# Two transformer layers: gated linear attention, then latent attention, each with FFN

A Trainium2 kernel in Tile, and a series of changes to it. Each change is traced through the code, then its result is given.

The kernel runs a gated linear attention layer and a multi-head latent attention layer, each followed by a gated convolutional FFN, over 512 latent and 256 context tokens held as eight 128-row chunks. Most products split their operands into a rounded high part and a low part and add three matmuls in PSUM (`mm3`). `weave` interleaves generators by their relative progress, so projections, attention cores and modulation work are emitted side by side for TensorE, VectorE, ScalarE and GpSimd. Tiles come from tagged pools with a fixed number of buffers. Data dependencies and slot releases, tracked per tile, order the engines.

## The inputs

The reference program's inputs, by name, type and shape:

~~~text
x: float32 [1, 512, 1024]
c: float32 [1, 1024]
ctx: float32 [1, 256, 1024]
c_ctx: float32 [1024]
w_ada: float32 [2, 1024, 6144]
b_ada: float32 [2, 6144]
norm_mix: float32 [2, 1024]
norm_ffn: float32 [2, 1024]
gla_w_in: float32 [1, 1024, 3072]
gla_gate_w1: float32 [1, 2, 1024, 16]
gla_gate_w2: float32 [1, 2, 16, 512]
gla_gate_b: float32 [1, 2, 512]
gla_out_norm: float32 [1, 256]
gla_w_out: float32 [1, 1024, 1024]
mla_w_down: float32 [1, 1024, 704]
mla_q_lora_norm: float32 [1, 384]
mla_kv_lora_norm: float32 [1, 256]
mla_w_uq: float32 [1, 384, 1536]
mla_w_ukv: float32 [1, 256, 2048]
mla_q_norm: float32 [1, 192]
mla_k_norm: float32 [1, 192]
mla_w_out: float32 [1, 1024, 1024]
ffn_w_up: float32 [2, 1024, 5632]
ffn_conv_w: float32 [2, 3, 5632]
ffn_conv_b: float32 [2, 5632]
ffn_w_down: float32 [2, 2816, 1024]
~~~

## The kernel

This version passes the check below. Parts that the changes do not touch are left out, as marked.

~~~python
import heapq
import math
from contextlib import ExitStack, contextmanager
import concourse.bass as bass
import concourse.tile as tile
from concourse import mybir
F32 = mybir.dt.float32
F32R = mybir.dt.float32r
BF16 = mybir.dt.bfloat16
I32 = mybir.dt.int32
AF = mybir.ActivationFunctionType
ALU = mybir.AluOpType
AX = mybir.AxisListType
PSUM = bass.MemoryType.PSUM
DRAM = bass.MemoryType.DRAM
P = 128
D = 1024
KT = 8
L = 512
C = 256
T = L + C
EPS = 1e-6
NF = 22
GROUPS = ((0, 2), (2, 4), (6, 4), (10, 4), (14, 4), (18, 4))
LAT = (0, L)
CTX = (L, T)
V_NM = (0, 16)
V_NF = (8, 24)
V_BADA = (32, 80)
V_GB = 128
V_ON = 136
V_QL = 138
V_KVL = 141
V_QN = 143
V_KN = 144
V_CW = 145
V_CB = V_CW + 2 * 3 * 44
V_C = V_CB + 2 * 44
NV = V_C + 16
K_ID = 0
K_DIAG2 = 128
K_UP = 256
NK = 384
MOD_PE = (1, 2, 4)
MOD_POOL = (
# ... lines 46 to 48 left out
MOD_STAGE = (0, 1, 2)
START_LOADS = ("m0", "m1", "w0", "w1", "w2", "m3", "m2", "m5", "m4", "ctx", "w3", "m7", "m6")
COND_AFTER = (3, 7)
CTX_NORM = 5
CTX_LAG = 5
def weave(*streams):
    live = [[g, total, sum(start)] for g, total, *start in streams]
    while live:
        s = min(live, key=lambda x: x[2])
        try:
            step = next(s[0])
            s[2] += step[0] if isinstance(step, tuple) else step / s[1]
        except StopIteration:
            live.remove(s)
def paced(units):
    for g, total in units:
        left = 1.0
        for cost in g:
            left -= cost / total
            yield (cost / total,)
        yield (left,)
def seq(*gens):
    for g in gens:
        yield from g
def run_all(g):
    for _ in g:
        pass
class Later:
    ENGINES = ("tensor", "vector", "scalar", "gpsimd", "sync")
# ... lines 78 to 94 left out
        def __init__(self, later, name):
            self.later, self.name = later, name
        def __getattr__(self, op):
            return lambda *args, **kw: self.later.record(self.name, op, args, kw)
    @contextmanager
    def tile_pool(self, **kw):
        with self.tc.tile_pool(**kw) as pool:
            yield pool
            self.flush()
# ... lines 104 to 155 left out
    def flush(self):
# ... lines 157 to 185 left out
        def release(i):
            heapq.heappush(queue[ops[i][0]], (ready[i], i))
# ... lines 188 to 191 left out
        while any(queue.values()) or any(heap.values()):
# ... lines 193 to 204 left out
            for j in needs[i]:
                ready[j] = max(ready[j], end[i] + self.after.get((e, ops[j][0]), 0.0))
                left[j] -= 1
                if not left[j]:
                    release(j)
        assert len(plan) == count, "instructions wait for each other"
        for name, l in users.items():
            self.done[name] = max(end[i] for i in l)
# ... lines 213 to 219 left out
class Net:
# ... lines 221 to 253 left out
    def ffn_order(gi):
        f0, gs = GROUPS[gi]
        ups = [("up", i) for i in range(f0, f0 + gs)]
        downs = [("down", *GROUPS[gi - 1], c) for c in range(GROUPS[gi - 1][1])] if gi else []
        if gi == len(GROUPS) - 1:
            order = [ups[0], downs[0], ups[1], downs[1], *ups[2:], *downs[2:]]
        else:
            order = []
            for j in range(max(len(ups), len(downs))):
                order += ups[j : j + 1] + downs[j : j + 1]
        return order
# ... lines 265 to 277 left out
    def ahead(self, n):
        while len(self.wgot) < n and self.wnext < len(self.wsrc):
            k = self.wsrc[self.wnext]
            self.wnext += 1
            self.wgot.append((k, self.weight(k, *self.source(k), self.hold.get(k))))
    def get(self, key, ahead=2):
        self.ahead(ahead + 1)
        k, w = self.wgot.pop(0)
        assert k == key, (k, key)
        return w
    def split(self, hi, lo, src):
        nc = self.nc
        nc.scalar.copy(hi, src)
        nc.vector.tensor_tensor(lo, src, hi.bitcast(F32), op=ALU.subtract)
    def weight(self, key, src, shape, pool=None):
# ... lines 293 to 298 left out
        def tile(t):
            if pool is None:
                return self.W.tile([P, 1024], F32R, tag="w" + t, name="w" + t)
            self.held += 1
            return pool.tile([P, 1024], F32R, name=f"keep_{t}{self.held}")
# ... lines 304 to 311 left out
    def stage(self, name="ws"):
        return self.WS.tile([P, 1024], F32, tag="ws", name=name)
    def mm3(self, out, wh, wl, xh, xl, first, last):
        mm = self.nc.tensor.matmul
        mm(out, wh, xh, start=first, stop=False)
        mm(out, wh, xl, start=False, stop=False)
        mm(out, wl, xh, start=False, stop=last)
    def mm2(self, out, w, n, xh, xl, first, last):
        mm = self.nc.tensor.matmul
        if not last:
# ... lines 322 to 325 left out
    def G(self, name):
        return self.ps.tile([P, self.wide], F32, tag="G", name=name, bufs=self.banks["G"])
    def m(self, name, tag="m"):
        return self.ps.tile([P, 512], F32, tag=tag, name=name, bufs=self.banks[tag])
    @contextmanager
    def phase(self, name, wide=1024, **banks):
        self.wide = wide
        with self.tc.tile_pool(name="ps" + name, bufs=1, space=PSUM, reuse_waits="tile") as self.ps:
            self.banks = banks
            yield
    def lin(self, w, H, segs, done, nk=KT, k0=0, cols=None):
        G = self.G("G")
        for lo, hi in segs:
            for k in range(nk):
                ks = slice(k * P, (k + 1) * P) if cols is None else cols(k)
                x, y = H[0][k0 + k][:, lo:hi], H[1][k0 + k][:, lo:hi]
                self.mm3(G[:, lo:hi], w[0][:, ks], w[1][:, ks], x, y, k == 0, k == nk - 1)
                if k % 2 or k == nk - 1:
                    yield 6 * (hi - lo) / 2400.0
        done(G)
# ... lines 346 to 364 left out
    def ada_bias(self, layer, chunk, conds):
        nc = self.nc
        for c in conds:
            m = self.mod[layer][:, c, chunk * 8 : chunk * 8 + 8]
            b = V_BADA[layer] + chunk * 8
            nc.vector.tensor_tensor(m, m, self.vec[:, b : b + 8], op=ALU.add)
    def ada_chunk(self, layer, ch, conds=(0, 1)):
        for nt in range(8):
            self.ada(layer, ch, nt, conds)
            yield 1.0
        self.ada_bias(layer, ch, conds)
    def gain(self, layer, which, conds):
        nc = self.nc
        v = (V_NM, V_NF)[which][layer]
        out = self.const.tile([P, 2, KT], F32, name=f"gain{layer}{which}", tag=f"gain{layer}{which}")
        ch = 1 + 3 * which
        for c in conds:
            nc.vector.scalar_tensor_tensor(
                out[:, c], self.mod[layer][:, c, ch * 8 : ch * 8 + 8], 1.0, self.vec[:, v : v + 8], op0=ALU.add, op1=ALU.mult
            )
        return out
# ... lines 386 to 395 left out
    def token_rstd(self, pool, acc, nt):
        ps = self.colsum(acc, nt, "ssq")
        r = pool.tile([P, 8], F32, tag="nr", name="nr", bufs=2)
# ... lines 399 to 404 left out
    def sumsq(self, pool, acc, x, first, n, bufs=1):
        nc = self.nc
        if first:
            nc.scalar.activation(acc[:, :n], x, AF.Square)
        else:
            sq = pool.tile([P, L], F32, tag="nsq", name="nsq", bufs=bufs)
            nc.scalar.activation(sq[:, :n], x, AF.Square)
            nc.vector.tensor_tensor(acc[:, :n], acc[:, :n], sq[:, :n], op=ALU.add)
    def new_H(self):
        return [[self.H.tile([P, T], F32R, tag=t, name=t) for _ in range(KT)] for t in ("hh", "hl")]
    def modulate(self, y, x, g, rb, shift, h, l):
        nc = self.nc
        nc.vector.scalar_tensor_tensor(y, x, g, rb, op0=ALU.mult, op1=ALU.mult)
        nc.scalar.activation(h, y, AF.Identity, bias=shift)
        nc.vector.scalar_tensor_tensor(l, y, shift, h.bitcast(F32), op0=ALU.add, op1=ALU.subtract)
    def norm_seg(self, pool, X, layer, which, cond, seg, g, H):
        nc = self.nc
        lo, hi = seg
        n = hi - lo
        acc = pool.tile([P, L], F32, tag="nacc", name="nacc", bufs=1)
        for k in range(KT):
            self.sumsq(pool, acc, X[k][:, lo:hi], k == 0, n)
        r = self.token_rstd(pool, acc, n // P)
        rows = self.m("rows")
        self.spread(rows, r, n // P)
        rb = pool.tile([P, L], F32, tag="nrb", name="nrb", bufs=1)
        nc.scalar.copy(rb[:, :n], rows[:, :n])
        for k in range(KT):
            y = pool.tile([P, L], F32, tag="ny", name="ny", bufs=2)
            sh = self.mod[layer][:, cond, 3 * which * 8 + k : 3 * which * 8 + k + 1]
            self.modulate(y[:, :n], X[k][:, lo:hi], g[:, cond, k : k + 1], rb[:, :n], sh, H[0][k][:, lo:hi], H[1][k][:, lo:hi])
    def setup(self, ctx):
        tc, nc, a = self.tc, self.nc, self.a
        self.const = ctx.enter_context(tc.tile_pool(name="const", bufs=1))
        self.W = ctx.enter_context(tc.tile_pool(name="W", bufs=3))
        self.WS = ctx.enter_context(tc.tile_pool(name="ws", bufs=3))
        self.dram = ctx.enter_context(tc.tile_pool(name="dram", bufs=1, space=DRAM))
        cst = self.const
        self.vec = cst.tile([P, NV], F32, name="vec")
        self.kon = cst.tile([P, NK], F32, name="kon")
        self.mod = [cst.tile([P, 2, 48], F32, name=f"mod{i}") for i in range(2)]
        self.ones = cst.tile([P, P], F32, name="ones")
        self.mhalf = cst.tile([P, 16], F32, name="mhalf")
        nc.vector.memset(self.ones, 1.0)
        nc.vector.memset(self.mhalf, -0.5)
        self.ident = self.kon[:, K_ID : K_ID + P]
    def start(self, st):
# ... lines 452 to 457 left out
        X = [st.tile([P, T], F32, name=f"x{k}") for k in range(KT)]
# ... lines 459 to 462 left out
        def load(k, lo, hi):
            nc.sync.dma_start(X[k][:, lo:hi], a["xT"][:, k, lo:hi])
        def load_ada(k):
            src = a["wadk"] if k in MOD_PE else a["wada"][0]
            wa[k] = {}
            for ch in (1, 0):
                wa[k][ch] = self.stage("wa0") if k in MOD_STAGE else st.tile([P, D], F32, tag="wa", name="wa0", bufs=8)
                nc.sync.dma_start(wa[k][ch], src[ch * 8 + k])
        def load_first(pair):
            ws.append(st.tile([P, 2, n], F32, tag="firsts", name="firsts", bufs=3))
            nc.sync.dma_start(ws[-1], a["wfirst"][pair])
# ... lines 474 to 484 left out
        cT = st.tile([P, KT, 2], F32, name="cT")
        nc.scalar.activation(cT.rearrange("p k c -> p (k c)"), self.vec[:, V_C : V_C + 16], AF.Silu)
        acc = st.tile([P, T], F32, name="sacc")
        rb = st.tile([P, T], F32, name="rb")
        gain = st.tile([P, 2, KT], F32, name="gain00")
        G = []
# ... lines 491 to 494 left out
        def squares(k, lo, hi):
            self.sumsq(st, acc[:, lo:hi], X[k][:, lo:hi], k == 0, hi - lo, 4)
# ... lines 497 to 502 left out
        def dots(k, c):
            m, b = self.mod[0], V_BADA[0] + k
            if k in MOD_PE:
# ... lines 506 to 512 left out
                row = st.tile([2, 2 * P], F32, tag="row", name="row", bufs=1)
# ... lines 514 to 522 left out
            else:
                for ch in (1, 0):
                    prod = st.tile([P, D], F32, tag="prod", name="prod", bufs=1) if (k, ch, c) in MOD_POOL else None
# ... lines 526 to 531 left out
        H = self.new_H()
# ... lines 533 to 545 left out
        def split_first(k):
            if k < 6:
                w = [self.W.tile([P, 1024], F32R, tag=t, name=t)[:, : 2 * n].rearrange("p (k n) -> p k n", k=2) for t in ("wh", "wl")]
            else:
                w = [st.tile([P, 2, n], F32R, name=f"first{t}{k}") for t in "hl"]
# ... lines 551 to 581 left out
    def gla(self, og_stack):
# ... lines 583 to 585 left out
        st = stp.enter_context(tc.tile_pool(name="start", bufs=1))
# ... lines 587 to 589 left out
        ogp = og_stack.enter_context(tc.tile_pool(name="og", bufs=1, side="right", reuse_waits="tile"))
        with ExitStack() as ctx:
            g = self.g = ctx.enter_context(tc.tile_pool(name="gla", bufs=1, reuse_waits="tile"))
            w2s = self.stage("w2s").rearrange("p (d f) -> p d f", d=2)
            nc.sync.dma_start(w2s, a["gw2"])
            self.keep = g.tile([P, T + 1], BF16, tag="keep", name="keep")
            nc.vector.memset(self.keep, 1.0)
            nc.vector.memset(self.keep[:, ::P], 0.0)
            w2 = self.w2 = g.tile([P, 2, 512], F32R, tag="w2", name="w2")
            nc.scalar.copy(w2, w2s)
            nc.vector.tensor_tensor(w2[32:64], w2s[32:64], w2[32:64].bitcast(F32), op=ALU.subtract)
            U = self.U = g.tile([P, T], F32R, tag="U", name="U")
            for c, (lo, hi) in enumerate((LAT, CTX)):
                n = hi - lo
                nc.scalar.copy(U[:, lo:hi], mu[c][:, :n])
                nc.vector.tensor_tensor(U[64:96, lo:hi], mu[c][64:96, :n], U[64:96, lo:hi].bitcast(F32), op=ALU.subtract)
            hs = [dict() for _ in range(4)]
            og = [ogp.tile([P, 2, T], F32, tag=f"og{h}", name=f"og{h}") for h in range(4)]
            self.take_q(hs[0], Gq)
            self.take_k(hs[0], Gk)
            for c, (lo, hi) in enumerate((LAT, CTX)):
                nc.scalar.activation(og[0][:, 0, lo:hi], mr[c][:, : hi - lo], AF.Silu)
            hs[0]["gated"] = {0}
            run_all(self.gates(hs[0], 0))
            run_all(self.values(hs[0], 0))
            weave(
                (seq(self.gate_out(hs[0], 0, (1,), og[0]), self.proj(hs[1], 1)), 39.0),
                (self.core(hs[0], 0, og[0]), 18.0),
                (self.ada_chunk(0, 2), 8.0),
            )
            weave(
                (seq(self.gate_out(hs[1], 1, (0, 1), og[1]), self.proj(hs[2], 2)), 47.0),
                (self.core(hs[1], 1, og[1]), 18.0),
                (self.ada_chunk(0, 4), 8.0),
            )
            weave(
                (seq(self.gate_out(hs[2], 2, (0, 1), og[2]), self.proj(hs[3], 3)), 47.0),
                (self.core(hs[2], 2, og[2]), 18.0),
                (self.ada_chunk(0, 3), 8.0),
            )
            weave(
                (seq(self.gate_out(hs[3], 3, (0, 1), og[3]), self.out_first(og)), 28.0),
                (self.core(hs[3], 3, og[3]), 18.0),
                (self.ada_chunk(0, 5), 8.0),
            )
            run_all(self.out_first_end(og))
    def take_q(self, s, G):
        s["q"] = self.g.tile([P, T], F32, tag="q", name="q", bufs=1)
        self.nc.scalar.activation(s["q"], G[:, :T], AF.Copy, scale=1.0 / math.sqrt(128.0))
    def take_k(self, s, G):
        s["k"] = self.g.tile([P, T], F32, tag="k", name="k", bufs=1)
        self.nc.scalar.copy(s["k"], G[:, :T])
    def proj(self, s, hd):
        yield from self.lin(self.get(("win", hd)), self.Hc, (LAT, CTX), lambda G: self.take_q(s, G))
        yield from self.lin(self.get(("win", 4 + hd)), self.Hc, (LAT, CTX), lambda G: self.take_k(s, G))
        yield from self.gates(s, hd)
        yield from self.values(s, hd)
    def gate_out(self, s, hd, tiles, out):
        def take(i, G):
            self.nc.scalar.activation(out[:, i], G[:, :T], AF.Silu)
            s.setdefault("gated", set()).add(i)
        for i in tiles:
            yield from self.lin(self.get(("win", 16 + 2 * hd + i)), self.Hc, (LAT, CTX), lambda G, i=i: take(i, G))
    def gates(self, s, hd):
        nc, g = self.nc, self.g
        s["Q"], s["K"], s["CF"] = [], [], []
        for d in range(2):
            G = self.G("Gz")
            for lo, hi in (LAT, CTX):
                nc.tensor.matmul(G[:, lo:hi], self.w2[:, d, hd * P : (hd + 1) * P], self.U[:, lo:hi], start=True, stop=True)
            yield 0.3
            gb = self.vec[:, V_GB + d * 4 + hd : V_GB + d * 4 + hd + 1]
            t1 = g.tile([P, T], F32, tag="t1", name="t1", bufs=1)
            gg = Qd = g.tile([P, T], F32, tag=f"Q{d}", name=f"Q{d}", bufs=2)
            nc.scalar.activation(t1, G[:, :T], AF.Abs, bias=gb)
            nc.vector.tensor_scalar(gg, G[:, :T], gb, 0.0, op0=ALU.add, op1=ALU.min)
            nc.scalar.preload_act_table_set("natural_log_exp_and_others")
            nc.scalar.activation(t1, t1, AF.Exp, scale=-1.0)
            nc.scalar.activation(t1, t1, AF.Ln, bias=1.0)
            nc.vector.tensor_tensor(gg, gg, t1, op=ALU.subtract)
            B = g.tile([P, 6, P], F32, tag=f"K{d}", name=f"K{d}", bufs=1)
            Bf = B.rearrange("p b t -> p (b t)")
            if d == 0:
                nc.vector.tensor_tensor_scan(Bf, self.keep[:, :T], gg, 0.0, op0=ALU.mult, op1=ALU.add)
            else:
                nc.vector.tensor_tensor_scan(Bf[:, ::-1], self.keep[:, T:0:-1], gg[:, ::-1], 0.0, op0=ALU.mult, op1=ALU.add)
            mid = B[:, :, 63 if d == 0 else 64]
            tot = B[:, :, 127 if d == 0 else 0]
            cf = g.tile([P, 6], F32, tag=f"cf{d}", name=f"cf{d}", bufs=2)
            nc.vector.tensor_tensor(cf, tot, mid, op=ALU.subtract)
            if d == 0:
                nc.vector.tensor_tensor(cf[:, 4:5], cf[:, 4:5], mid[:, 5:6], op=ALU.add)
                nc.vector.tensor_tensor(cf[:, 5:6], cf[:, 5:6], mid[:, 0:1], op=ALU.add)
                nc.vector.tensor_tensor(cf[:, 0:3], cf[:, 0:3], mid[:, 1:4], op=ALU.add)
            else:
                nc.vector.tensor_tensor(cf[:, 1:6], cf[:, 1:6], mid[:, 0:5], op=ALU.add)
            nc.scalar.activation(cf, cf, AF.Exp, scale=1.0 / 16.0)
            s["CF"].append(cf)
            md = g.tile([P, 6], F32, tag="md", name="md", bufs=1)
            nc.vector.tensor_copy(md, mid)
            nc.vector.tensor_tensor(B, B, md.unsqueeze(2).broadcast_to([P, 6, P]), op=ALU.subtract)
            nc.scalar.activation(Qd, Bf, AF.Exp, scale=1.0 / 16.0)
            nc.scalar.activation(Bf, Bf, AF.Exp, scale=-1.0 / 16.0)
            nc.vector.tensor_tensor(Qd, Qd, s["q"], op=ALU.mult)
            nc.vector.tensor_tensor(Bf, Bf, s["k"], op=ALU.mult)
            s["Q"].append(Qd)
            s["K"].append(Bf)
    def values(self, s, hd):
        nc, H = self.nc, self.Hc
        wv = [self.get(("wv", hd, 0)), self.get(("wv", hd, 1))]
        v = s["v"] = self.g.tile([P, 6, 256], F32, tag="v", name="v", bufs=2)
        for t in range(6):
            if t % 2 == 0:
                pair = self.m("vps", "v")
            ps = pair[:, t % 2 * 256 : (t % 2 + 1) * 256]
            for k in range(KT):
                wh, wl = (w[:, (k % 4) * 256 : (k % 4 + 1) * 256] for w in wv[k // 4])
                self.mm3(ps, H[0][k][:, self.blk[t]], H[1][k][:, self.blk[t]], wh, wl, k == 0, k == KT - 1)
                if k % 4 == 3:
                    yield 1.3
            if t % 2:
                nc.scalar.copy(v[:, t - 1 : t + 1].rearrange("p t f -> p (t f)"), pair)
    def core(self, s, hd, out):
# ... lines 713 to 717 left out
        At = g.tile([P, 6, P], F32, tag="A", name="A", bufs=1)
        for d in range(2):
            kt = g.tile([P, 6, P], F32, tag=f"KT{d}", name=f"KT{d}", bufs=1)
# ... lines 721 to 727 left out
        def scores(b):
            ps = self.m("scp")
            for d in range(2):
                nc.tensor.matmul(ps[:, d * P : (d + 1) * P], K[d][:, blk[b]], Q[d][:, blk[b]], start=True, stop=True)
            A = At[:, b]
            nc.vector.tensor_tensor(A, ps[:, P : 2 * P], self.kon[:, K_DIAG2 : K_DIAG2 + P], op=ALU.mult)
            nc.vector.copy_predicated(A, self.kon[:, K_UP : K_UP + P].bitcast(I32), ps[:, :P])
        def state(d, b, prev, bufs):
            ps = self.m("stp")
            nc.tensor.matmul(ps[:, :256], KTm[d][:, b], v[:, b], start=True, stop=True)
            Rn = g.tile([P, 256], F32, tag=f"R{d}", name=f"R{d}", bufs=bufs)
# ... lines 739 to 755 left out
        o = g.tile([P, 6, 256], F32, tag="o", name="o", bufs=1)
        ss = g.tile([P, 6], F32, tag="ss", name="ss", bufs=1)
# ... lines 758 to 769 left out
        r = g.tile([P, 6], F32, tag="orr", name="orr", bufs=1)
# ... lines 771 to 786 left out
    def out_first(self, og):
        O = self.O = self.new_H()
        self.X0 = []
        for n in range(2):
            x = self.xearly.tile([P, T], F32, name=f"x{n}")
            self.nc.sync.dma_start(x, self.a["xT"][:, n])
            self.X0.append(x)
        for k in range(6):
            self.split(O[0][k], O[1][k], og[k // 2][:, k % 2])
        self.part = []
        for n in range(2):
            w, G = self.get(("wog", n), ahead=1), self.G("G")
            self.part.append((w, G))
            yield from self.out_part(w, G, range(6))
    def out_part(self, w, G, ks):
        for lo, hi in (LAT, CTX):
            for k in ks:
                wk = [x[:, k * P : (k + 1) * P] for x in w]
                self.mm3(G[:, lo:hi], *wk, self.O[0][k][:, lo:hi], self.O[1][k][:, lo:hi], k == 0, k == KT - 1)
                yield 3 * (hi - lo) / 2400.0
    def out_first_end(self, og):
        for k in (6, 7):
            self.split(self.O[0][k], self.O[1][k], og[k // 2][:, k % 2])
        for n, (w, G) in enumerate(self.part):
            yield from self.out_part(w, G, (6, 7))
            self.residual(self.X0[n], G, 0, 2, n, (LAT, CTX))
    def gla_out(self, og, npool):
        nc, a = self.nc, self.a
        O, X = self.O, self.X0
        for n in range(2, KT):
            x = self.X.tile([P, T], F32, tag=f"x{n}", name=f"x{n}")
# ... lines 818 to 821 left out
        for n in range(2, KT):
            ws[n] = self.get(("wog", n), ahead=min(2, 7 - n))
            run_all(self.lin(ws[n], O, (LAT,), done(n, LAT)))
        g = self.gain(0, 1, (0, 1))
        H = self.new_H()
        self.norm_seg(npool, X, 0, 1, 0, LAT, g, H)
        for n in range(2, KT):
            run_all(self.lin(ws[n], O, (CTX,), done(n, CTX)))
            self.ahead(min(n - 1, 3))
        self.norm_seg(npool, X, 0, 1, 1, CTX, g, H)
        return X, H
    def residual(self, x, G, layer, chunk, n, segs):
        for lo, hi in segs:
            col = chunk * 8 + n
            c = 1 if lo >= L else 0
# ... lines 837 to 839 left out
    def ffn(self, X, H, layer, segs, first, nfirst, extra, last):
        tc, nc, a = self.tc, self.nc, self.a
        n = segs[-1][1]
        with ExitStack() as ctx:
            f = ctx.enter_context(tc.tile_pool(name=f"ffn{layer}", bufs=1, reuse_waits="tile"))
            store = {}
            if len(last) > 1:
                self.hold = {("wdn", layer, *GROUPS[-1], 0): f}
            else:
                ups = [("wup", layer, half * NF + i) for i in range(nfirst) for half in range(2)]
                self.hold = dict.fromkeys(ups[3:], f)
            store.update(enumerate(self.ffn_first(f, H, layer, segs, first, nfirst)))
            for gi in range(len(GROUPS)):
                for kind, *x in self.ffn_order(gi):
                    if kind == "up":
                        i = x[0]
                        if i >= nfirst:
                            store[i] = self.ffn_up(f, H, layer, segs, i)
                        extra(i)
                    else:
                        self.ffn_down(X, layer, segs, *x, store)
            f0, gs = GROUPS[-1]
            if len(last) == 1:
                for c in range(4):
                    self.ffn_down(X, layer, last, f0, gs, c, store)
                return
            ws = []
            for c in range(4):
                ws.append(self.get(("wdn", layer, f0, gs, c), ahead=min(2, 3 - c)))
                self.ffn_down(X, layer, last[:1], f0, gs, c, store, ws[c])
            yield
            for i, c in enumerate((1, 2, 3, 0)):
                self.ffn_down(X, layer, last[1:], f0, gs, c, store, ws[c])
                self.ahead(min(i + 1, 3))
    def ffn_first(self, f, H, layer, segs, first, count):
        n = segs[-1][1]
        ws = [[self.get(("wup", layer, half * NF + i)) for half in range(2)] for i in range(count)]
        Gs = [[self.G("Gu") for half in range(2)] for i in range(count)]
        for lo, hi in first:
            for i in range(count):
                for k in range(KT):
                    ks = slice(k * P, (k + 1) * P)
                    x, y = H[0][k][:, lo:hi], H[1][k][:, lo:hi]
                    for w, G in zip(ws[i], Gs[i]):
                        self.mm3(G[:, lo:hi], w[0][:, ks], w[1][:, ks], x, y, k == 0, k == KT - 1)
        for i in range(count):
            z = [f.tile([P, n], F32, tag=f"z{half}", name=f"z{half}", bufs=2) for half in range(2)]
            for half in range(2):
                self.conv(z[half], Gs[i][half], layer, half * NF + i, segs)
            yield self.gated(f, z, n)
    def ffn_up(self, f, H, layer, segs, i):
        n = segs[-1][1]
        z = [f.tile([P, n], F32, tag=f"z{half}", name=f"z{half}", bufs=2) for half in range(2)]
        for half in range(2):
            j = half * NF + i
            run_all(self.lin(self.get(("wup", layer, j)), H, segs, lambda G: self.conv(z[half], G, layer, j, segs)))
        return self.gated(f, z, n)
    def gated(self, f, z, n):
        nc = self.nc
        nc.scalar.activation(z[1], z[1], AF.Silu)
        nc.vector.tensor_tensor(z[0], z[0], z[1], op=ALU.mult)
        ph = f.tile([P, n], F32R, tag="ph", name="ph", bufs=8)
        pl = f.tile([P, n], F32R, tag="pl", name="pl", bufs=8)
        self.split(ph, pl, z[0])
        return ph, pl
    def conv(self, zt, G, layer, j, segs):
        nc = self.nc
        n = segs[-1][1]
        cw = [self.vec[:, V_CW + (layer * 3 + w) * 44 + j : V_CW + (layer * 3 + w) * 44 + j + 1] for w in range(3)]
        cb = self.vec[:, V_CB + layer * 44 + j : V_CB + layer * 44 + j + 1]
        nc.scalar.activation(zt, G[:, :n], AF.Identity, bias=cb, scale=cw[1])
        for lo, hi in segs:
            nc.vector.scalar_tensor_tensor(
                zt[:, lo + 1 : hi], G[:, lo : hi - 1], cw[0], zt[:, lo + 1 : hi], op0=ALU.mult, op1=ALU.add
            )
            nc.vector.scalar_tensor_tensor(
                zt[:, lo : hi - 1], G[:, lo + 1 : hi], cw[2], zt[:, lo : hi - 1], op0=ALU.mult, op1=ALU.add
            )
    def ffn_down(self, X, layer, segs, f0, gs, c, store, w=None):
        w = w or self.get(("wdn", layer, f0, gs, c))
        O = [[store[i][j] for i in range(f0, f0 + gs)] for j in range(2)]
        for i in range(8 // gs):
            n = c * (8 // gs) + i
            cols = lambda k: slice((i // 2 * gs + k) * 256 + i % 2 * P, (i // 2 * gs + k) * 256 + (i % 2 + 1) * P)
            run_all(self.lin(w, O, segs, lambda G: self.residual(X[n], G, layer, 5, n, segs), nk=gs, cols=cols))
    def tables(self, p, q):
        nc, a = self.nc, self.a
        rope = q.tile([P, 4, P], F32, name="rope")
        gpe = q.tile([P, P], F32, name="gpe")
# ... lines 929 to 931 left out
        for g0 in (0, 64):
            t = (q if g0 else p).tile([P, 4, 2, 64], F32, name=f"tab{g0}")
            gp = gpe[:, g0 : g0 + 64]
            nc.vector.tensor_tensor(t[:, :, 0], rope[:, :, :64], gp.unsqueeze(1).broadcast_to([P, 4, 64]), op=ALU.mult)
            for ax in range(2):
                for hf in range(2):
                    o = ax * 32 + hf * 16
                    s = ax * 32 + (1 - hf) * 16
                    nc.vector.tensor_tensor(
                        t[:, :, 1, o : o + 16],
                        rope[:, :, 64 + o : 64 + o + 16],
                        gp[:, s : s + 16].unsqueeze(1).broadcast_to([P, 4, 16]),
                        op=ALU.mult,
                    )
            tabs.append(t)
        return tabs[0], tabs[1], gpe
    def compress(self, p, q, H, which, tiles, segs, whole, first=False):
        nc = self.nc
        v0 = V_QL if which == "q" else V_KVL
        st = self.cst.setdefault(which, dict(h={}, l={}))
        if "acc" not in st:
            st["acc"] = q.tile([P, whole], F32, tag="cacc" + which, name="cacc", bufs=1)
        def take(i, G, segs):
            lo, hi = segs[0][0], segs[-1][1]
            if i not in st["h"]:
                st["h"][i] = p.tile([P, whole], F32R, name=f"c{which}h{i}", tag=f"c{which}h{i}")
                st["l"][i] = p.tile([P, whole], F32R, name=f"c{which}l{i}", tag=f"c{which}l{i}")
            gv = self.vec[:, v0 + i : v0 + i + 1]
            self.sumsq(q, st["acc"][:, lo:hi], G[:, lo:hi], i == 0, hi - lo)
            ch, cl = st["h"][i][:, lo:hi], st["l"][i][:, lo:hi]
            nc.scalar.activation(ch, G[:, lo:hi], AF.Copy, scale=gv)
            nc.vector.scalar_tensor_tensor(cl, G[:, lo:hi], gv, ch.bitcast(F32), op0=ALU.mult, op1=ALU.subtract)
        n0 = 0 if which == "q" else 3
        ws = [self.get(("wmd", n0 + i)) for i in tiles[:2]] if first else []
        if first:
            Gs = [self.G("Gc") for _ in ws]
            lo, hi = segs[0]
            for k in range(KT):
                ks = slice(k * P, (k + 1) * P)
                for w, G in zip(ws, Gs):
                    self.mm3(G[:, lo:hi], w[0][:, ks], w[1][:, ks], H[0][k][:, lo:hi], H[1][k][:, lo:hi], k == 0, k == KT - 1)
            for i, G in zip(tiles, Gs):
                take(i, G, segs)
        for i in tiles[len(ws) :]:
            run_all(self.lin(self.get(("wmd", n0 + i)), H, segs, lambda G: take(i, G, segs)))
    def low_rank_scale(self, p, which, n, lo, hi):
        nc = self.nc
        r = self.rr
        for k in ("r", "r2"):
            if k + which not in r:
                r[k + which] = p.tile([P, 8], F32, name=k + which)
# ... lines 983 to 987 left out
    def mla_down(self, X, H, g, p, pq, q, npool):
# ... lines 989 to 992 left out
        kp = q.tile([P, T], F32, name="kp")
        kt = q.tile([P, 6, 64], F32, name="kt")
# ... lines 995 to 999 left out
        def rotary_key(lo, hi):
            w = self.get(("wmd", 5))[0]
            G = self.G("G")
# ... lines 1003 to 1023 left out
        sq = q.tile([P, 6, 64], F32, name="ksq")
        nc.scalar.activation(sq, kt, AF.Square)
        ss = q.tile([P, 6], F32, name="kss")
        nc.vector.tensor_reduce(ss, sq, axis=AX.X, op=ALU.add)
        rk = q.tile([P, 6], F32, name="krs")
        self.rstd(rk, ss, 1.0 / 64)
        nc.vector.tensor_tensor(kt, kt, rk.unsqueeze(2).broadcast_to([P, 6, 64]), op=ALU.mult)
        kr = pq.tile([P, 6, 2, 64], F32, name="krr")
# ... lines 1032 to 1035 left out
        kph = r["kph"] = p.tile([P, T], F32R, name="kph")
        kpl = r["kpl"] = p.tile([64, T], F32R, name="kpl")
        def finish():
            G = self.G("Gkr")
# ... lines 1040 to 1044 left out
    def rotate(self, pool, out, x, tab, n, name):
        nc = self.nc
        a_ = pool.tile([P, n, 64], F32, tag="ra" + name, name="ra", bufs=1)
        b_ = pool.tile([P, n, 64], F32, tag="rb" + name, name="rb", bufs=1)
# ... lines 1049 to 1056 left out
    def mla_uq(self, p, hp):
        nc, r = self.nc, self.rr
        w = [self.get(("wuq", hp, i)) for i in range(2)]
        qr = self.qr = self.mq.tile([P, 4, 2, 192], F32, tag="qr", name="qr", bufs=1)
        for t in range(4):
# ... lines 1062 to 1068 left out
            yield 1.46
        q8 = qr.rearrange("p t h f -> p (t h) f")
        ss = p.tile([P, 2, 4, 2], F32, tag="qss", name="qss", bufs=2)
        s8 = ss.rearrange("p c t h -> p c (t h)")
        for i in range(2):
            sq = p.tile([P, 4, 192], F32, tag="sq", name="qsq", bufs=1)
            i4 = slice(4 * i, 4 * i + 4)
            nc.scalar.activation(sq, q8[:, i4], AF.Square)
            nc.vector.tensor_reduce(s8[:, 0, i4], sq[:, :, :128], axis=AX.X, op=ALU.add)
            nc.vector.tensor_reduce(s8[:, 1, i4], sq[:, :, 128:], axis=AX.X, op=ALU.add)
        nc.vector.tensor_scalar(s8[:, 0], s8[:, 0], 1.0 / 128, None, op0=ALU.mult)
        nc.vector.tensor_scalar(s8[:, 1], s8[:, 1], 1.0 / 64, None, op0=ALU.mult)
        self.head_rstd([ss[:, c] for c in range(2)], ss.rearrange("p c t h -> p (c t h)"), "q", 4, 2)
        nc.vector.tensor_tensor(q8[:, :, :128], q8[:, :, :128], s8[:, 0].unsqueeze(2).broadcast_to([P, 8, 128]), op=ALU.mult)
        nc.vector.tensor_tensor(q8[:, :, 128:], q8[:, :, 128:], s8[:, 1].unsqueeze(2).broadcast_to([P, 8, 64]), op=ALU.mult)
    def head_rstd(self, parts, flat, name, nt, nh):
        nc, r = self.nc, self.rr
        r2 = r["r2" + name][:, :nt].unsqueeze(2).broadcast_to([P, nt, nh])
        rr = r["r" + name][:, :nt].unsqueeze(2).broadcast_to([P, nt, nh])
        for s in parts:
            nc.vector.tensor_tensor(s, s, r2, op=ALU.mult)
        nc.vector.tensor_scalar(flat, flat, EPS, None, op0=ALU.add)
        nc.gpsimd.tensor_tensor(flat, flat, self.mhalf[:, : flat.shape[-1]], op=ALU.pow)
        for s in parts:
            nc.vector.tensor_tensor(s, s, rr, op=ALU.mult)
    def mla_kv(self, p, hd, out):
        nc, r = self.nc, self.rr
        wh, wl = self.get(("wukv", hd))
        kr = out["kr"] = p.tile([P, 6, 128], F32, tag="kr", name="kr", bufs=2)
        ss = p.tile([P, 6, 1], F32, tag="kss2", name="kss2", bufs=2)
        junk = p.tile([P, 128], BF16, tag="junk", name="junk", bufs=1)
        V = out["V"] = []
        for t in range(6):
# ... lines 1102 to 1108 left out
            vh = p.tile([P, P], F32R, tag="vh", name="vh", bufs=18)
            vl = p.tile([P, P], F32R, tag="vl", name="vl", bufs=18)
# ... lines 1111 to 1119 left out
    def mla_rope(self, p, hd, out):
        qp = out["qp"] = p.tile([P, 4, 2, 64], F32, tag="qp", name="qp", bufs=1)
        out["qr"] = self.qr
        self.rotate(p, qp, self.qr[:, :, hd % 2, 128:], self.rr["tq"], 4, "q")
    def mla_qT(self, p, hd, out):
# ... lines 1125 to 1130 left out
        qh = p.tile([P, L], F32R, tag="qh", name="qh", bufs=2)
        ql = p.tile([P, L], F32R, tag="ql", name="ql", bufs=2)
# ... lines 1133 to 1136 left out
    def mla_qpT(self, p, out):
# ... lines 1138 to 1141 left out
        qe = p.tile([P, L], F32R, tag="qe", name="qe", bufs=2)
# ... lines 1143 to 1146 left out
    def mla_kT(self, p, out):
        nc, kr = self.nc, out["kr"]
        gk = self.vec[:, V_KN : V_KN + 1]
        kh = p.tile([P, T], F32R, tag="kh", name="kh", bufs=2)
        kl = p.tile([P, T], F32R, tag="kl", name="kl", bufs=2)
# ... lines 1152 to 1160 left out
    def mla_scores(self, p, t, hd, Ps):
# ... lines 1162 to 1168 left out
        G = self.G("Gs")
# ... lines 1170 to 1174 left out
        st = p.tile([P, 4], F32, tag="st", name="st", bufs=6)
        nc.vector.tensor_reduce(st[:, 0:1], G[:, :T], axis=AX.X, op=ALU.max, negate=True)
        nc.vector.tensor_scalar(st[:, 1:2], st[:, 0:1], scale, None, op0=ALU.mult)
        pr = p.tile([P, T], F32, tag="P", name="pr", bufs=4)
# ... lines 1179 to 1182 left out
    def mla_av(self, p, half, hd, Ps, O):
        nc = self.nc
        po = self.m("av", "av")
        V = hd["V"]
# ... lines 1187 to 1191 left out
        for j in range(3):
# ... lines 1193 to 1198 left out
            ph = p.tile([P, L], F32R, tag="pth", name="pth", bufs=2)
            pl = p.tile([P, L], F32R, tag="ptl", name="ptl", bufs=2)
# ... lines 1201 to 1210 left out
    def mla_heads(self, mp, O, finish, out_a):
        hs = [dict() for _ in range(8)]
        Ps = {}
        def scores(u):
            h, half = divmod(u, 2)
            for t in (2 * half, 2 * half + 1):
                self.mla_scores(mp, t, hs[h], Ps.setdefault(h, {}))
                yield 1.62
        def av(u):
            h, half = divmod(u, 2)
            yield from self.mla_av(mp, half, hs[h], Ps[h], (O[0][h], O[1][h]))
# ... lines 1222 to 1226 left out
        qT = lambda h: self.mla_qT(mp, h, hs[h])
        qpT = lambda h: self.mla_qpT(mp, hs[h])
        uq = lambda h: self.mla_uq(mp, h // 2)
        run_all(seq(kv(0), turn(0), qT(0), qpT(0)))
        finish()
        run_all(seq(kv(1), kT(0)))
        def prepare(u):
            h = u // 2 + 1
            if h < 8:
                if u % 2 == 0:
                    yield from seq(turn(h), qT(h), qpT(h))
                    if h % 2 and h < 7:
                        yield from uq(h + 1)
                else:
                    yield from kT(h)
                    if h < 7:
                        yield from kv(h + 1)
        total = lambda u: (1.0 + 5.9 * (u % 4 == 0) if u % 2 == 0 else 4.6)
        weave(
            (paced((av(u), 3.25) for u in range(16)), 1.0, 1.3),
            (paced((scores(u), 3.25) for u in range(16)), 1.0),
            (seq(paced((prepare(u), total(u)) for u in range(13)), paced([(seq(prepare(13), out_a()), 5.0)])), 1.0),
        )
    def run(self, out):
        tc, nc, a = self.tc, self.nc, self.a
        with ExitStack() as ctx:
            self.setup(ctx)
            xspill = self.dram.tile([P, KT, L], F32, name="xspill")
            self.H = ctx.enter_context(tc.tile_pool(name="H", bufs=8, side="right"))
            adas = ctx.enter_context(ExitStack())
            self.adap = adas.enter_context(tc.tile_pool(name="ada", bufs=1, side="right"))
            self.cb = self.adap.tile([P, 2, D], F32, name="cb")
            self.junk = self.adap.tile([P, D], BF16, name="junk")
            og_stack = ctx.enter_context(ExitStack())
            Xst = ctx.enter_context(ExitStack())
            self.xearly = Xst.enter_context(tc.tile_pool(name="X0", bufs=1))
            with self.phase("0", G=2, v=1, m=3):
                og = self.gla(og_stack)
            self.X = Xst.enter_context(tc.tile_pool(name="X", bufs=1, reuse_waits="tile"))
            npool = Xst.enter_context(tc.tile_pool(name="norm0", bufs=1, reuse_waits="tile"))
            ps1 = ctx.enter_context(ExitStack())
            ps1.enter_context(self.phase("1", G=3, m=2))
            with tc.tile_pool(name="wog", bufs=1, reuse_waits="tile") as wp:
                self.hold = {("wog", n): wp for n in range(5, 8)}
                X, H = self.gla_out(og, npool)
            og_stack.close()
            jobs = [(ch, nt) for ch in (1, 0, 2, 4, 3, 5) for nt in range(8)]
            def extra(i):
                for ch, nt in jobs[max(i - 2, 0) * 3 : max(i - 1, 0) * 3]:
                    self.ada(1, ch, nt, (0, 1) if ch < 2 else (0,))
                if i == 18:
                    for ch in range(6):
                        self.ada_bias(1, ch, (0, 1) if ch < 2 else (0,))
            for _ in self.ffn(X, H, 0, (LAT, CTX), (LAT, CTX), 1, extra, (LAT, CTX)):
                g = self.gain(1, 0, (0, 1))
                H = self.new_H()
                self.norm_seg(npool, X, 1, 0, 0, LAT, g, H)
            adas.close()
            mst = ctx.enter_context(ExitStack())
            mc = mst.enter_context(tc.tile_pool(name="mc", bufs=1, side="right", reuse_waits="tile"))
            mqs = mst.enter_context(ExitStack())
            mq = mqs.enter_context(tc.tile_pool(name="mq", bufs=1, side="right", reuse_waits="tile"))
            with tc.tile_pool(name="md", bufs=1, reuse_waits="tile") as q:
                finish = self.mla_down(X, H, g, mc, mq, q, npool)
                for n in range(KT):
                    nc.gpsimd.dma_start(xspill[:, n], X[n][:, :L])
            ps1.close()
            Xst.close()
            Ot = self.new_H()
            O = [[o[:, :L] for o in os] for os in Ot]
            X = []
            halves = ((0, C), (C, L))
            def product(half, seg, c, w):
                for i in range(2):
                    n = 2 * c + i
                    cols = lambda k: slice(i * 512 + k * P, i * 512 + (k + 1) * P)
                    yield from self.lin(w, O, (seg,), lambda G: self.residual(X[n], G, 1, 2, n, (seg,)), nk=4, k0=4 * half, cols=cols)
            def out_a():
                mqs.close()
                xp = mst.enter_context(tc.tile_pool(name="X1", bufs=1, side="right", reuse_waits="tile"))
                self.hold = {("womh", 1, 0): xp}
                for n in range(KT):
                    x = xp.tile([P, L], F32, name=f"y{n}")
                    nc.sync.dma_start(x, xspill[:, n])
                    X.append(x)
                for c in range(4):
                    yield from product(0, LAT, c, self.get(("womh", 0, c)))
            with self.phase("2", G=2, pt=1, av=1, pre=2), tc.tile_pool(name="mp", bufs=1, reuse_waits="tile") as mp:
                self.mla_heads(mp, O, finish, out_a)
            with self.phase("3", wide=512, G=6, m=2), tc.tile_pool(name="norm1", bufs=1, reuse_waits="tile") as npool:
                g = self.gain(1, 1, (0,))
                ws = []
                for c in range(4):
                    ws.append(self.get(("womh", 1, c), ahead=min(2, 3 - c)))
                    run_all(product(1, halves[0], c, ws[c]))
                H = self.new_H()
                self.norm_seg(npool, X, 1, 1, 0, halves[0], g, H)
                for i, c in enumerate((1, 2, 3, 0)):
                    run_all(product(1, halves[1], c, ws[c]))
                    self.ahead(min(i + 1, 3))
                self.norm_seg(npool, X, 1, 1, 0, halves[1], g, H)
                for _ in self.ffn(X, H, 1, (LAT,), halves, 2, lambda i: None, (LAT,)):
                    pass
# ... lines 1330 to 1351 left out
def kernel(**inputs):
# ... lines 1353 to 1384 left out
    arrays["gpe"] = np.tile(np.concatenate([i["mla_q_norm"][0, 128:], i["mla_k_norm"][0, 128:]])[None], (128, 1))
# ... lines 1386 to 1390 left out
    w1 = np.tile(w1, (1, 1, 4))
# ... lines 1392 to 1398 left out
    arrays["gw2"] = np.tile(w2.reshape(32, 2, 512), (4, 1, 1))
# ... lines 1400 to 1410 left out
    a = {
        k[3:]: nc.dram_tensor(k, v.shape, _mybir.dt.from_np(v.dtype), kind="ExternalInput").ap() for k, v in arrays.items()
    }
    out = nc.dram_tensor("out_x", (128, KT, L), F32, kind="ExternalOutput").ap()
# ... lines 1415 to 1420 left out
~~~

## The check

Each version is built for the chip and then run in the instruction-level simulator with its race detector on. The run must end, and the outputs must be finite and agree with the reference within bounds. A version can fail by a data race (a PSUM bank conflict among them), a semaphore race, a deadlock, NaN or inf, wrong values, a read of memory that it has not written, or a refusal by the build. The simulator fills memory that was never written with NaN and refuses most reads of bytes that still belong to an earlier tile. Tile gives a tile its slot at its first write; tiles of one tag take their slots in the order in which the code first writes them, while other ready work may be reordered; a deadlock over slots is found when the kernel is built.

## Change 1, to the kernel above

This one passes the check and is taken as given; a later change starts from it.

~~~diff
--- before.py
+++ after.py
@@ -51,6 +51,7 @@
 COND_AFTER = (3, 7)
 CTX_NORM = 5
 CTX_LAG = 5
+NORM_POOL = (3, 6)
 def weave(*streams):
     live = [[g, total, sum(start)] for g, total, *start in streams]
     while live:
@@ -618,18 +619,18 @@
                 (self.ada_chunk(0, 2), 8.0),
             )
             weave(
-                (seq(self.gate_out(hs[1], 1, (0, 1), og[1]), self.proj(hs[2], 2)), 47.0),
-                (self.core(hs[1], 1, og[1]), 18.0),
+                (seq(self.gate_out(hs[1], 1, (0, 1), og[1]), self.proj(hs[2], 2)), 46.0),
+                (self.core(hs[1], 1, og[1]), 28.0),
                 (self.ada_chunk(0, 4), 8.0),
             )
             weave(
-                (seq(self.gate_out(hs[2], 2, (0, 1), og[2]), self.proj(hs[3], 3)), 47.0),
-                (self.core(hs[2], 2, og[2]), 18.0),
+                (seq(self.gate_out(hs[2], 2, (0, 1), og[2]), self.proj(hs[3], 3)), 49.0),
+                (self.core(hs[2], 2, og[2]), 28.0),
                 (self.ada_chunk(0, 3), 8.0),
             )
             weave(
-                (seq(self.gate_out(hs[3], 3, (0, 1), og[3]), self.out_first(og)), 28.0),
-                (self.core(hs[3], 3, og[3]), 18.0),
+                (seq(self.gate_out(hs[3], 3, (0, 1), og[3]), self.out_first(og)), 26.0),
+                (self.core(hs[3], 3, og[3]), 28.0),
                 (self.ada_chunk(0, 5), 8.0),
             )
             run_all(self.out_first_end(og))
~~~

## Change 2, on top of change 1

~~~diff
--- before.py
+++ after.py
@@ -838,7 +838,7 @@
             self.nc.vector.scalar_tensor_tensor(
                 x[:, lo:hi], G[:, lo:hi], self.mod[layer][:, c, col : col + 1], x[:, lo:hi], op0=ALU.mult, op1=ALU.add
             )
-    def ffn(self, X, H, layer, segs, first, nfirst, extra, last):
+    def ffn(self, X, H, layer, segs, first, tiles, extra, last):
         tc, nc, a = self.tc, self.nc, self.a
         n = segs[-1][1]
         with ExitStack() as ctx:
@@ -847,15 +847,14 @@
             if len(last) > 1:
                 self.hold = {("wdn", layer, *GROUPS[-1], 0): f}
             else:
-                ups = [("wup", layer, half * NF + i) for i in range(nfirst) for half in range(2)]
-                self.hold = dict.fromkeys(ups[3:], f)
-            store.update(enumerate(self.ffn_first(f, H, layer, segs, first, nfirst)))
+                self.hold = {("wup", layer, half * NF + i): f for half, i in tiles[3:]}
+            zs = {}
+            self.ffn_first(f, H, layer, segs, first, tiles, zs)
             for gi in range(len(GROUPS)):
                 for kind, *x in self.ffn_order(gi):
                     if kind == "up":
                         i = x[0]
-                        if i >= nfirst:
-                            store[i] = self.ffn_up(f, H, layer, segs, i)
+                        store[i] = self.ffn_up(f, H, layer, segs, i, zs.pop(i, {}))
                         extra(i)
                     else:
                         self.ffn_down(X, layer, segs, *x, store)
@@ -872,31 +871,31 @@
             for i, c in enumerate((1, 2, 3, 0)):
                 self.ffn_down(X, layer, last[1:], f0, gs, c, store, ws[c])
                 self.ahead(min(i + 1, 3))
-    def ffn_first(self, f, H, layer, segs, first, count):
-        n = segs[-1][1]
-        ws = [[self.get(("wup", layer, half * NF + i)) for half in range(2)] for i in range(count)]
-        Gs = [[self.G("Gu") for half in range(2)] for i in range(count)]
+    def ffn_first(self, f, H, layer, segs, first, tiles, zs):
+        ws = [self.get(("wup", layer, half * NF + i)) for half, i in tiles]
+        Gs = [self.G("Gu") for _ in tiles]
         for lo, hi in first:
-            for i in range(count):
+            for j in range(0, len(tiles), 2):
                 for k in range(KT):
                     ks = slice(k * P, (k + 1) * P)
                     x, y = H[0][k][:, lo:hi], H[1][k][:, lo:hi]
-                    for w, G in zip(ws[i], Gs[i]):
+                    for w, G in zip(ws[j : j + 2], Gs[j : j + 2]):
                         self.mm3(G[:, lo:hi], w[0][:, ks], w[1][:, ks], x, y, k == 0, k == KT - 1)
-        for i in range(count):
-            z = [f.tile([P, n], F32, tag=f"z{half}", name=f"z{half}", bufs=2) for half in range(2)]
-            for half in range(2):
-                self.conv(z[half], Gs[i][half], layer, half * NF + i, segs)
-            yield self.gated(f, z, n)
-    def ffn_up(self, f, H, layer, segs, i):
+        for (half, i), G in zip(tiles, Gs):
+            z = zs.setdefault(i, {})
+            z[half] = self.ztile(f, half, segs)
+            self.conv(z[half], G, layer, half * NF + i, segs)
+    @staticmethod
+    def ztile(f, half, segs):
+        return f.tile([P, segs[-1][1]], F32, tag=f"z{half}", name=f"z{half}", bufs=2)
+    def ffn_up(self, f, H, layer, segs, i, z):
+        nc = self.nc
         n = segs[-1][1]
-        z = [f.tile([P, n], F32, tag=f"z{half}", name=f"z{half}", bufs=2) for half in range(2)]
         for half in range(2):
-            j = half * NF + i
-            run_all(self.lin(self.get(("wup", layer, j)), H, segs, lambda G: self.conv(z[half], G, layer, j, segs)))
-        return self.gated(f, z, n)
-    def gated(self, f, z, n):
-        nc = self.nc
+            if half not in z:
+                z[half] = self.ztile(f, half, segs)
+                j = half * NF + i
+                run_all(self.lin(self.get(("wup", layer, j)), H, segs, lambda G: self.conv(z[half], G, layer, j, segs)))
         nc.scalar.activation(z[1], z[1], AF.Silu)
         nc.vector.tensor_tensor(z[0], z[0], z[1], op=ALU.mult)
         ph = f.tile([P, n], F32R, tag="ph", name="ph", bufs=8)
@@ -1242,9 +1241,9 @@
                     yield from kT(h)
                     if h < 7:
                         yield from kv(h + 1)
-        total = lambda u: (1.0 + 5.9 * (u % 4 == 0) if u % 2 == 0 else 4.6)
+        total = lambda u: (0.9 + 6.1 * (u % 4 == 0) if u % 2 == 0 else 4.6)
         weave(
-            (paced((av(u), 3.25) for u in range(16)), 1.0, 1.3),
+            (paced((av(u), 3.25) for u in range(16)), 1.0, 1.4),
             (paced((scores(u), 3.25) for u in range(16)), 1.0),
             (seq(paced((prepare(u), total(u)) for u in range(13)), paced([(seq(prepare(13), out_a()), 5.0)])), 1.0),
         )
@@ -1278,7 +1277,7 @@
                 if i == 18:
                     for ch in range(6):
                         self.ada_bias(1, ch, (0, 1) if ch < 2 else (0,))
-            for _ in self.ffn(X, H, 0, (LAT, CTX), (LAT, CTX), 1, extra, (LAT, CTX)):
+            for _ in self.ffn(X, H, 0, (LAT, CTX), (LAT, CTX), [(0, 0), (1, 0)], extra, (LAT, CTX)):
                 g = self.gain(1, 0, (0, 1))
                 H = self.new_H()
                 self.norm_seg(npool, X, 1, 0, 0, LAT, g, H)
@@ -1326,7 +1325,7 @@
                     run_all(product(1, halves[1], c, ws[c]))
                     self.ahead(min(i + 1, 3))
                 self.norm_seg(npool, X, 1, 1, 0, halves[1], g, H)
-                for _ in self.ffn(X, H, 1, (LAT,), halves, 2, lambda i: None, (LAT,)):
+                for _ in self.ffn(X, H, 1, (LAT,), halves, [(0, 0), (1, 0), (0, 1), (1, 1)], lambda i: None, (LAT,)):
                     pass
             for n in range(KT):
                 nc.sync.dma_start(out[:, n], X[n])
~~~

The change makes `ffn_first` take a list of tiles and leave its `conv` results in `zs` for `ffn_up` to gate, and it shifts the pacing in `mla_heads`. Two things are to be checked: whether the tags `z0` and `z1`, with two buffers each, hold every result until `ffn_up` consumes it, and whether the four `P` slots are released to `mla_scores` under the later start of `av`.

For layer 1 the list is `[(0, 0), (1, 0), (0, 1), (1, 1)]`, so `ffn_first` makes two `z0` and two `z1` tiles, which fit `bufs=2`. Weight keys come in the old order 0, 22, 1, 23, and `tiles[3:]` still names key 23. Layer 0 makes one tile of each tag. `ffn_order(0)` yields up 0 and up 1; `zs.pop(i, {})` hands over what exists, and a half found in `z` is gated without a second `lin`. The third `z0` is written at up 2, after up 0's `split` in the code, and up 0's gating needs nothing of up 2.

`paced` closes every unit at 1.0 through `yield (left,)`, so the new `total` only redistributes steps inside a unit. Scores write `P` tiles at positions 0, 0.498, 1.0, 1.498, 2.0 and 2.498. `av(0)` spans 1.4 to 2.4 and reads the first two. The fifth tile waits for those reads, which need the first two tiles and head 0's `V`, all emitted before `av(0)`, and no later `P` tile; the sixth follows all of `av(0)`. From u = 2 on, unit u reuses the tiles of `av(u - 2)`, which ends at u + 0.4, so the slots keep coming free.

Verdict: it passes the check.

Result: the version passed the check.

## Change 3, on top of change 2

~~~diff
--- before.py
+++ after.py
@@ -433,7 +433,13 @@
         for k in range(KT):
             y = pool.tile([P, L], F32, tag="ny", name="ny", bufs=2)
             sh = self.mod[layer][:, cond, 3 * which * 8 + k : 3 * which * 8 + k + 1]
-            self.modulate(y[:, :n], X[k][:, lo:hi], g[:, cond, k : k + 1], rb[:, :n], sh, H[0][k][:, lo:hi], H[1][k][:, lo:hi])
+            gk = g[:, cond, k : k + 1]
+            if k in NORM_POOL:
+                nc.gpsimd.tensor_tensor(y[:, :n], X[k][:, lo:hi], rb[:, :n], op=ALU.mult)
+                nc.scalar.activation(y[:, :n], y[:, :n], AF.Identity, bias=sh, scale=gk)
+                self.split(H[0][k][:, lo:hi], H[1][k][:, lo:hi], y[:, :n])
+                continue
+            self.modulate(y[:, :n], X[k][:, lo:hi], gk, rb[:, :n], sh, H[0][k][:, lo:hi], H[1][k][:, lo:hi])
     def setup(self, ctx):
         tc, nc, a = self.tc, self.nc, self.a
         self.const = ctx.enter_context(tc.tile_pool(name="const", bufs=1))
@@ -614,8 +620,8 @@
             run_all(self.gates(hs[0], 0))
             run_all(self.values(hs[0], 0))
             weave(
-                (seq(self.gate_out(hs[0], 0, (1,), og[0]), self.proj(hs[1], 1)), 39.0),
-                (self.core(hs[0], 0, og[0]), 18.0),
+                (seq(self.gate_out(hs[0], 0, (1,), og[0]), self.proj(hs[1], 1)), 34.0),
+                (self.core(hs[0], 0, og[0]), 28.0),
                 (self.ada_chunk(0, 2), 8.0),
             )
             weave(
@@ -624,13 +630,13 @@
                 (self.ada_chunk(0, 4), 8.0),
             )
             weave(
-                (seq(self.gate_out(hs[2], 2, (0, 1), og[2]), self.proj(hs[3], 3)), 49.0),
-                (self.core(hs[2], 2, og[2]), 28.0),
+                (seq(self.gate_out(hs[2], 2, (0, 1), og[2]), self.proj(hs[3], 3)), 47.0),
+                (self.core(hs[2], 2, og[2]), 18.0),
                 (self.ada_chunk(0, 3), 8.0),
             )
             weave(
-                (seq(self.gate_out(hs[3], 3, (0, 1), og[3]), self.out_first(og)), 26.0),
-                (self.core(hs[3], 3, og[3]), 28.0),
+                (seq(self.gate_out(hs[3], 3, (0, 1), og[3]), self.out_first(og)), 28.0),
+                (self.core(hs[3], 3, og[3]), 18.0),
                 (self.ada_chunk(0, 5), 8.0),
             )
             run_all(self.out_first_end(og))
~~~

The change moves part of `norm_seg` for chunks 3 and 6 to GpSimd and ScalarE, raises the first `weave`'s `core` total, and lowers those of the last two. Two things are to be checked: whether `core(hs[2])` can release `K0` and `K1` to `gates(hs[3])` without a circular wait, and whether each `ny` tile stays held until `split` has read it.

In the third weave four `lin` calls of 7.68 and one 0.3 step precede the first scan of `gates(hs[3])`: 31.02/47 = 0.66, where `core` stands at 11.9 of 18. Before, all of `core` had been emitted by then; the reads of `K0`, in `transposed` and `scores`, still come ahead of the scan in the code. The slot is released only after all of them. `core(hs[2])` uses `hs[2]`, filled in the previous weave, and `og[2]`, whose `gate_out` comes first in the same `seq`. `scp` and `stp` use the `m` banks, while `Gz` uses `G` and is read before the scan. `Q0` has two slots, and `hs[3]` takes that of `hs[1]`, whose `core` ended a weave earlier. Nothing in `core(hs[2])` waits for `gates(hs[3])`, so `K0` and `K1` are released. In the first weave `gates(hs[1])` waits in the same way for `core(hs[0])`, and the fourth weave holds no `gates`.

The `ny` tag has two buffers, so the tile of chunk 3 may be followed in its slot by that of chunk 5. Chunk 3's tile has four accessors: the GpSimd product, the affine in place, and both instructions of `split`. The release depends on all four, and none of them reads chunk 5. Each `y` stays whole until `split` has read it.

Verdict: it passes the check.

Result: the version passed the check.

## Change 4, on top of change 2

~~~diff
--- before.py
+++ after.py
@@ -433,7 +433,13 @@
         for k in range(KT):
             y = pool.tile([P, L], F32, tag="ny", name="ny", bufs=2)
             sh = self.mod[layer][:, cond, 3 * which * 8 + k : 3 * which * 8 + k + 1]
-            self.modulate(y[:, :n], X[k][:, lo:hi], g[:, cond, k : k + 1], rb[:, :n], sh, H[0][k][:, lo:hi], H[1][k][:, lo:hi])
+            gk = g[:, cond, k : k + 1]
+            if k in NORM_POOL:
+                nc.gpsimd.tensor_tensor(y[:, :n], X[k][:, lo:hi], rb[:, :n], op=ALU.mult)
+                nc.scalar.activation(y[:, :n], y[:, :n], AF.Identity, bias=sh, scale=gk)
+                self.split(H[0][k][:, lo:hi], H[1][k][:, lo:hi], y[:, :n])
+                continue
+            self.modulate(y[:, :n], X[k][:, lo:hi], gk, rb[:, :n], sh, H[0][k][:, lo:hi], H[1][k][:, lo:hi])
     def setup(self, ctx):
         tc, nc, a = self.tc, self.nc, self.a
         self.const = ctx.enter_context(tc.tile_pool(name="const", bufs=1))
@@ -614,8 +620,8 @@
             run_all(self.gates(hs[0], 0))
             run_all(self.values(hs[0], 0))
             weave(
-                (seq(self.gate_out(hs[0], 0, (1,), og[0]), self.proj(hs[1], 1)), 39.0),
-                (self.core(hs[0], 0, og[0]), 18.0),
+                (seq(self.gate_out(hs[0], 0, (1,), og[0]), self.proj(hs[1], 1)), 34.0),
+                (self.core(hs[0], 0, og[0]), 28.0),
                 (self.ada_chunk(0, 2), 8.0),
             )
             weave(
@@ -957,7 +963,8 @@
                 st["h"][i] = p.tile([P, whole], F32R, name=f"c{which}h{i}", tag=f"c{which}h{i}")
                 st["l"][i] = p.tile([P, whole], F32R, name=f"c{which}l{i}", tag=f"c{which}l{i}")
             gv = self.vec[:, v0 + i : v0 + i + 1]
-            self.sumsq(q, st["acc"][:, lo:hi], G[:, lo:hi], i == 0, hi - lo)
+            for l, h in segs:
+                self.sumsq(q, st["acc"][:, l:h], G[:, l:h], i == 0, h - l)
             ch, cl = st["h"][i][:, lo:hi], st["l"][i][:, lo:hi]
             nc.scalar.activation(ch, G[:, lo:hi], AF.Copy, scale=gv)
             nc.vector.scalar_tensor_tensor(cl, G[:, lo:hi], gv, ch.bitcast(F32), op0=ALU.mult, op1=ALU.subtract)
~~~

The change gives `norm_seg` a GpSimd branch for chunks 3 and 6, re-paces the first `weave` of `gla`, and makes `compress` call `sumsq` once per segment. Two things are to be checked: whether the segments cover every column of `st["acc"]` that is read later, each written first at `i == 0`, and whether `K0` and `K1` free their slots under the new interleaving.

`take` still reads `G[:, lo:hi]` into `ch`, while `lin` writes `G` only in the columns of `segs` and the `first` branch only in `segs[0]`. That unchanged read already requires segments without a hole between `lo` and `hi`. The loop `for l, h in segs` thus visits the columns the single call visited. At `i == 0` every segment takes the direct `AF.Square` into its slice of `acc`; later tiles add to the same slices. `sq` is 512 wide, enough for `LAT` at 512 or `CTX` at 256. With one `nsq` buffer a second segment's square waits for the first one's add, which needs only `acc` and `sq`.

In the first weave `gates(hs[1])` scans into `K0` at (3 × 7.68 + 0.3)/34 = 0.686, and `core`, whose steps sum to about 17.5 of 28, has then been emitted whole. The scan waits for the reads in `core(hs[0])`, such as `K[d][:, blk[b]]`. Their inputs come from `gates(hs[0])` and `values(hs[0])`, both emitted by `run_all` before the weave. `Gz` and `t1` have been read by then, so `core` needs nothing that the scan withholds.

Verdict: it passes the check.

Result: the version passed the check.
